# A change to a kernel

A Trainium2 kernel in Tile. Each change is traced through the code before it is run; then its result is given, and at the end why.

## The inputs

From the reference program:

~~~python
D_MODEL = 1024
BATCH = 1
SEQ = 512
DEPTH = 2
HEAD_DIM = 64
BRANCH_WIDTH = D_MODEL // 4
N_HEADS = BRANCH_WIDTH // HEAD_DIM
N_BRANCHES = 5
DIFF_QK_DIM = HEAD_DIM // 2
DIL_PATTERNS = ((128, 1), (512, 4), (2048, 16))
S5_GROUP = 16
S5_GROUPS = BRANCH_WIDTH // S5_GROUP
S5_STATE = 64
S5_DT_MIN = 1e-3
S5_DT_MAX = 1e-1
CMP_BLOCK = 32
CMP_STRIDE = 16
CMP_HIDDEN = 256
SLC_BLOCK = 64
N_SELECT = 16
WINDOW = 512
MEM_LEN = 256
MEM_HEADS = 4
ROPE_THETA = 10000.0
Q_BLOCK = 128
G_BLOCK = 64
RMS_EPS = 1e-6
NEG_INF = -1e30
FORCE_SCORE = 1e9
IN_SIZES = (BRANCH_WIDTH, BRANCH_WIDTH, BRANCH_WIDTH, BRANCH_WIDTH,
            BRANCH_WIDTH, BRANCH_WIDTH, BRANCH_WIDTH, BRANCH_WIDTH,
            BRANCH_WIDTH, BRANCH_WIDTH,
            BRANCH_WIDTH, HEAD_DIM, HEAD_DIM, HEAD_DIM, HEAD_DIM, HEAD_DIM, HEAD_DIM,
            3 * N_HEADS, BRANCH_WIDTH,
            MEM_HEADS * HEAD_DIM, MEM_HEADS * HEAD_DIM)
IN_COLS = sum(IN_SIZES)
~~~

The reference program's inputs, by name, type and shape:

~~~text
x: float32 [1, 512, 1024]
mem: float32 [1, 256, 1024]
norm_g: float32 [2, 1024]
w_in: float32 [2, 1024, 3980]
diff_lambda: float32 [2, 4, 32]
diff_subln_g: float32 [2, 64]
s5_lambda_re: float32 [2, 16, 64]
s5_lambda_im: float32 [2, 16, 64]
s5_log_dt: float32 [2, 16]
s5_b_re: float32 [2, 16, 64, 16]
s5_b_im: float32 [2, 16, 64, 16]
s5_c_re: float32 [2, 16, 16, 64]
s5_c_im: float32 [2, 16, 16, 64]
s5_d: float32 [2, 16, 16]
w_glu: float32 [2, 256, 512]
b_glu: float32 [2, 512]
nsa_pe: float32 [2, 2, 32, 64]
nsa_w1: float32 [2, 2, 2048, 256]
nsa_w2: float32 [2, 2, 256, 64]
mem_norm_g: float32 [2, 1024]
w_mem_kv: float32 [2, 1024, 512]
w_merge: float32 [2, 1024, 5120]
b_merge: float32 [2, 5120]
w_branch: float32 [2, 5, 256, 1024]
w_out: float32 [2, 1024, 1024]
final_g: float32 [1024]
~~~

## The kernel

This version passes the check below. Parts that the changes do not touch are left out, as marked.

~~~python
import math
from contextlib import ExitStack
import numpy as np
import concourse.bass as bass
import concourse.tile as tile
from concourse import mybir
F32 = mybir.dt.float32
F32R = mybir.dt.float32r
AF = mybir.ActivationFunctionType
ALU = mybir.AluOpType
AX = mybir.AxisListType
L = 2
D = 1024
S = 512
KD = D // 128
BW = 256
HD = 64
NH = 4
MEM = 256
EPS = 1e-6
NEG = -1e30
# ... lines 22 to 29 stand in the diff
RG = {'acc': 3, 'sc': 3, 'o': 2}
AL = {'pt': 'sc', 'ms': 'sc'}
CPACE = 800
SPARE = 1
LAT = 100
# ... lines 35 to 38 left out
RANK = {'att': 1, 'cmp': 1, 'rec': 2, 'ch': 3, 'proj': 4, 'trunk': 5, 'mem': 6}
# ... lines 40 to 49 left out
_OFF = dict(zip(_NAMES, np.concatenate([[0], np.cumsum(_SIZES)[:-1]]).tolist()))
_TURN = np.arange(64).reshape(2, 2, 16).transpose(1, 0, 2).reshape(64)
def _unit_columns():
    u = {}
    ar = np.arange
    for n in ("a_q", "a_k", "a_v", "a_z", "b_v", "b_z", "c_u", "c_z", "d_z", "e_q", "e_z"):
        for i in range(2):
            u[f"{n}{i}"] = _OFF[n] + 128 * i + ar(128)
# ... lines 58 to 61 left out
    u["dk1"] = np.concatenate([_OFF["d_kc"] + ar(64), _OFF["d_vc"] + ar(64)])
    u["dv"] = np.concatenate([_OFF["d_vs"] + ar(64), _OFF["d_vw"] + ar(64)])
    return u
_WIN = _unit_columns()
_UIDX = {n: i for i, n in enumerate(_WIN)}
# ... lines 67 to 76 left out
_COLS = {}
_NCOL = 0
def _add_col(name, n):
    global _NCOL
    _COLS[name] = (_NCOL, n)
    _NCOL += n
for _l in range(L):
    _add_col(f"norm_g{_l}", 8)
    _add_col(f"mem_g{_l}", 8)
# ... lines 86 to 92 stand in the diff
_add_col("li", 16)
_add_col("ldt", 16)
_NKEEP = _NCOL
_NCONST = 906
for _l in range(L):
    _add_col(f"dl{_l}", 128)
def _layouts(p):
    f = np.float32
    def kmaj(w):
        k, m = w.shape[0] // 128, w.shape[1]
        return np.ascontiguousarray(w.reshape(k, 128, m).transpose(1, 0, 2).reshape(128, k * m))
# ... lines 104 to 111 stand in the diff
        cols[:, o:o + n] = a
    for l in range(L):
        w_in = p["w_in"][l]
        for n, c in _WIN.items():
# ... lines 116 to 119 left out
        for n in range(5):
            for j in range(2):
                w = p["w_branch"][l, n][:, 512 * j:512 * j + 512].reshape(2, 128, 4, 128).transpose(1, 2, 0, 3)
                wu[l, _UIDX[f"branch{2 * n + j}"]] = w.reshape(128, 1024)
# ... lines 124 to 128 left out
        for kv in range(2):
            w1 = kmaj(p["nsa_w1"][l, kv]).reshape(128, 16, 256)
            for j in range(4):
                wu[l, _UIDX[f"cmp{kv * 4 + j}"]] = w1[:, 4 * j:4 * j + 4].reshape(128, 1024)
            w2 = p["nsa_w2"][l, kv]
            w2u[l, :, 128 * kv:128 * kv + 128] = kmaj(w2 if kv else w2[:, _TURN])
            pe = p["nsa_pe"][l, kv].reshape(16, 128).T
# ... lines 136 to 154 stand in the diff
    put("li", p["s5_lambda_im"].reshape(16, 128).T)
    put("ldt", np.repeat(p["s5_log_dt"].reshape(16, 2), 64, axis=1).T)
    def rope_tables(half):
        inv = (f(10000.0) ** (-np.arange(half, dtype=f) / f(half))).astype(f)
        ang = (np.arange(S, dtype=f)[:, None] * inv[None, :]).astype(f).astype(np.float64)
# ... lines 160 to 167 left out
    dist = 384 + pq - np.arange(S)[None, :]
    causal = np.where(dist >= 0, 0.0, NEG).astype(f)
    mult = ((dist >= 0) & (dist <= 128)) * 1 + ((dist >= 0) & (dist % 4 == 0) & (dist <= 512)) * 1 + ((dist >= 0) & (dist % 16 == 0)) * 1
# ... lines 171 to 173 left out
    consts = np.zeros((128, _NCONST), f)
    consts[:, 0:512] = causal
    consts[:, 512:640] = cm.reshape(128, 128)
# ... lines 177 to 180 left out
    for g in range(2):
        consts[:8, 770 + 4 * g:774 + 4 * g] = (r >> g)[:, None] == np.arange(4)[None, :]
    consts[:8, 778:906] = (r & 1)[:, None] == (np.arange(128) // 64)[None, :]
    return {
# ... lines 185 to 191 stand in the diff
class _Engine:
    def __init__(self, eng, ready, clock, per, fixed):
        self.eng, self.ready, self.clock, self.per, self.fixed = eng, ready, clock or self, per, fixed
        self.now = 0.0
    def __getattr__(self, name):
        def call(out, *args, **kw):
# ... lines 198 to 204 left out
            if self.eng is not None:
                getattr(self.eng, name)(out, *args, **kw)
        return call
    def cost(self, name, n, out, args):
        return self.fixed + n * (165 if ALU.pow in args else self.per * (1.5 if name == "tensor_tensor_scan" else 1))
# ... lines 210 to 215 left out
class _Queue(_Engine):
    moved = 0.0
    def dma_start(self, out, src):
        self.now = max(self.now, self.clock.now, self.ready.get(src.tensor.name, 0.0)) + (480 if out.shape[0] == 128 else 650)
        self.moved = max(self.moved, self.now + 680) + math.prod(out.shape) * 4 / 360
        self.ready[out.tensor.name] = self.moved + 920
        if self.eng is not None:
            self.eng.dma_start(out, src)
class _Later:
    def __init__(self, eng, ops):
        self.eng, self.ops = eng, ops
# ... lines 227 to 231 left out
class _Streams:
    def __init__(self, clock):
        self.clock, self.alive = clock, []
    def start(self, gen, rank):
        s = _Stream(gen, rank)
        at = next((i for i, x in enumerate(self.alive) if x.rank > rank), len(self.alive))
# ... lines 238 to 268 left out
        self.free = [(0.0, i) for i in range(count)]
    def take(self, name, dt=F32):
        yield lambda: self.free
        t, i = self.free.pop(0)
        yield t
        x = self.pool.tile([128, self.width], dt, tag=f"{self.tag}{i}", name=name)
        self.held[x.tensor.name] = i
        return x
    def give(self, x, when=0.0):
        self.free.append((when, self.held.pop(x.tensor.name)))
        self.free.sort()
class _Arena(_Ring):
# ... lines 281 to 283 left out
    def room(self, n, spare=0):
        def cond():
            if len(self.free) - self.asked < n + spare:
                return False
            self.asked += n
            return True
        return cond
# ... lines 291 to 297 left out
def _trace(ctx, tc, A, plan):
# ... lines 299 to 302 left out
    T = _Tensor(None if dry else nc.tensor, ready, None, 0.42, 0)
    V = _Engine(None if dry else nc.vector, ready, T, 1.042, 68)
    AC = _Engine(None if dry else nc.scalar, ready, T, 0.834, 90)
    G = _Engine(None if dry else nc.gpsimd, ready, T, 2.39, 30)
    SY = _Queue(None if dry else nc.sync, ready, T, 0, 450)
    streams = _Streams(T)
    spawn = streams.start
# ... lines 310 to 314 left out
    dr = pool("spill", space=bass.MemoryType.DRAM)
    psum = pool("psum", space=PS)
    uid = [0]
    def nm(s):
        uid[0] += 1
        return f"{s}_{uid[0]}"
    arena = _Arena(work, NSLOT)
# ... lines 322 to 324 left out
    def take(ring, dt=F32):
        return rings[AL.get(ring, ring)].take(nm(ring), dt)
    def give(ring, x, when=0.0):
        r = rings[AL.get(ring, ring)]
        if x.tensor.name not in r.held:
            r = next(y for y in rings.values() if x.tensor.name in y.held)
        r.give(x, when)
    def slot(s, dt=F32):
        arena.asked -= 1
        t, i = arena.free.pop(0)
        x = work.tile([128, 512], dt, tag=f"slot{i}", name=nm(s))
        arena.held[x.tensor.name] = i
        return x
    def slots(n, s, dt=F32R):
        return [slot(s, dt) for _ in range(n)]
    def free(*ts):
        for t in ts:
            if isinstance(t, (list, tuple)):
                free(*t)
            else:
                arena.give(t, T.now)
    def at(*ts):
        return max(at(*t) if isinstance(t, (list, tuple)) else ready.get(t.tensor.name, 0.0) for t in ts)
    def small(w, tag, dt=F32):
        return sm.tile([128, w], dt, tag=tag, name=nm(tag), bufs=8 if w <= 16 else 2)
    R = {}
    def need(*keys):
        return lambda: all(k in R for k in keys)
    def join(*ss):
        return lambda: all(s.done for s in ss)
# ... lines 355 to 358 left out
    ident = cst[:, 640:768]
# ... lines 360 to 363 left out
    def col(name, i=0, n=1):
        o, _ = _COLS[name]
        return cols[:, o + i:o + i + n]
    def split(hi, lo, src, eng=None):
# ... lines 368 to 371 left out
    def weights_in():
        for i, key in enumerate(plan):
            yield need(("memT", 0)) if i >= AHEAD else need(("x", min(i // 2, 2)))
            name, l, u, c, n = key
            raw = yield from take("raw")
            src = A[name][l] if u is None else A[name][l, u]
            SY.dma_start(raw[:, :n], src[:, c:c + n])
            loading.append((key, raw))
    def weights_hi():
        for key in plan:
            yield lambda: loading
            _, raw = loading.pop(0)
# ... lines 384 to 388 left out
    def weights_lo():
        for key in plan:
            yield lambda: copied
            raw, hi, lo = copied.pop(0)
# ... lines 393 to 398 left out
    def part(name, l, u, c, n=512):
        key = (name, l, u, c, n)
        if dry:
            order.append(key)
# ... lines 403 to 405 left out
            G.now += 1250
# ... lines 407 to 409 left out
        yield at(hi, lo)
# ... lines 411 to 414 left out
    def blocks(l, name, use, pace=0, after=None):
        for j in range(2):
            p = yield from part("wu", l, _UIDX[name], 512 * j)
            for i in range(4):
                c = slice(128 * i, 128 * i + 128)
                if after is not None:
# ... lines 421 to 424 left out
                yield T.now + (pace if i == 3 else 0)
    def mm3(out, a, b, start, stop):
        T.matmul(out, a[0], b[0], start=start, stop=False)
        T.matmul(out, a[0], b[1], start=False, stop=False)
# ... lines 429 to 435 stand in the diff
        scratch = slot("s5")
        ops = []
        v, g = _Later(V, ops), _Later(G, ops)
        used = [0]
        def t16(tag):
            used[0] += C16
            return scratch[:, used[0] - C16:used[0]]
        lr, li, ldt = col("lr", 0, 16), col("li", 0, 16), col("ldt", 0, 16)
        eb = t16("e")
        v.memset(eb, math.e)
        dt_ = t16("dt")
# ... lines 447 to 453 stand in the diff
        v.tensor_scalar(kk, th, 2.0 / math.pi, MAGIC, ALU.mult, ALU.add)
        v.tensor_scalar(kk, kk, MAGIC, None, ALU.subtract)
        r = t16("r")
        c1 = 1.5703125
        c2 = 4.83751296997e-4
        c3 = math.pi / 2 - c1 - float(np.float32(c2))
        v.scalar_tensor_tensor(r, kk, -c1, th, ALU.mult, ALU.add)
        v.scalar_tensor_tensor(r, kk, -float(np.float32(c2)), r, ALU.mult, ALU.add)
        v.scalar_tensor_tensor(r, kk, -c3, r, ALU.mult, ALU.add)
        m4 = t16("m4")
        v.tensor_scalar(m4, kk, 0.25, MAGIC, ALU.mult, ALU.add)
        v.tensor_scalar(m4, m4, MAGIC, -4.0, ALU.subtract, ALU.mult)
        v.tensor_add(m4, m4, kk)
        am = t16("am")
        v.tensor_scalar(am, m4, -1.0, None, ALU.mult)
        v.tensor_max(am, am, m4)
        qc, qs = t16("qc"), t16("qs")
        v.tensor_scalar(qc, am, -1.0, 1.0, ALU.mult, ALU.add)
        v.tensor_scalar(qs, am, -1.0, 2.0, ALU.mult, ALU.add)
        v.tensor_mul(qs, qs, m4)
        r2, ps, pc = t16("r2"), t16("ps"), t16("pc")
        v.tensor_mul(r2, r, r)
        v.tensor_scalar(ps, r2, 1.0 / 362880, -1.0 / 5040, ALU.mult, ALU.add)
        for c in (1.0 / 120, -1.0 / 6):
            v.tensor_mul(ps, ps, r2)
            v.tensor_scalar(ps, ps, c, None, ALU.add)
        v.tensor_mul(ps, ps, r2)
        v.tensor_mul(ps, ps, r)
        v.tensor_add(ps, ps, r)
        v.tensor_scalar(pc, r2, -1.0 / 3628800, 1.0 / 40320, ALU.mult, ALU.add)
        for c in (-1.0 / 720, 1.0 / 24, -0.5):
            v.tensor_mul(pc, pc, r2)
# ... lines 486 to 492 stand in the diff
        v.tensor_sub(cs, cs, t)
# ... lines 494 to 503 stand in the diff
        v.reciprocal(den, den)
        zr, zi = s5p["zr"], s5p["zi"]
        v.tensor_mul(zr, nr, lr)
        v.tensor_mul(t, ni, li)
        v.tensor_add(zr, zr, t)
        v.tensor_mul(zr, zr, den)
        v.tensor_mul(zi, ni, lr)
# ... lines 511 to 516 stand in the diff
        free(scratch)
    hb, hg, lam, lamsg = {}, {}, {}, {}
    def bias_params(l):
        hb[l] = cp.tile([128, 40], F32, name=f"hb{l}")
        V.tensor_scalar(hb[l], col(f"b_merge{l}", 0, 40), 0.5, None, ALU.mult)
        hg[l] = cp.tile([128, 4], F32, name=f"hg{l}")
        V.tensor_scalar(hg[l], col(f"b_glu{l}", 0, 4), 0.5, None, ALU.mult)
    def lambda_params(l):
        init = 0.8 - 0.6 * math.exp(-0.3 * l)
        pt = yield from take("tmp")
        pr = pt[:, 0:64].rearrange("p (a b) -> p a b", a=2)
        dlt = pt[:, 128:256]
        o, _ = _COLS[f"dl{l}"]
        SY.dma_start(dlt, A["cols"][:, o:o + 128])
        yield at(pt)
        dl = dlt.rearrange("p (a b c) -> p a b c", a=2, b=2)
        V.tensor_mul(pr, dl[:, :, 0, :], dl[:, :, 1, :])
        sd, eb, ex = (cp.tile([128, 2], F32, name=f"{n}{l}") for n in ("dls", "dle", "dlx"))
        V.tensor_reduce(sd, pr, AX.X, ALU.add)
        give("tmp", pt, V.now)
        V.memset(eb, math.e)
        yield V.now
        G.tensor_tensor(ex, eb, sd, ALU.pow)
        yield G.now
# ... lines 541 to 544 left out
        V.tensor_scalar(lamsg[l], col(f"subln{l}"), 1.0 - init, None, ALU.mult)
        R["lam", l] = True
    def rms_rows(ssp, n, inv, ntok=NT, ring="ms"):
# ... lines 548 to 554 left out
        pt = yield from take("ms")
# ... lines 556 to 595 left out
        AC.activation(gh[k], x, AF.Copy, scale=g)
# ... lines 597 to 599 left out
    def early_products(l):
# ... lines 601 to 603 left out
        for group in groups:
# ... lines 605 to 607 left out
            for j in range(2):
                ps = []
# ... lines 610 to 637 left out
    def make_h(l, ssp, xb):
        rep = yield from rms_rows(ssp, 4, 1.0 / D)
        hh, hl, _, used = R["g", l]
# ... lines 641 to 661 left out
    def mem_kv(l):
# ... lines 663 to 683 left out
        for k in range(KD):
            yield at(raws[k // 2], cols)
            c = slice(256 * (k % 2), 256 * (k % 2) + 256)
            raw, hi, lo, g = raws[k // 2][:, c], mh[k // 2][:, c], ml[k // 2][:, c], col(f"mem_g{l}", k)
# ... lines 688 to 711 left out
        js = []
# ... lines 713 to 724 left out
        for i in range(2):
            a = yield from take("acc")
            yield from blocks(l, f"mem{2 + i}", lambda k, w: mm3(a[:, :MEM], w, mk(k, slice(0, MEM)), k == 0, k == KD - 1))
            def put(pt, i=i):
                v = pt[:, :MEM].rearrange("p (m h d) -> p m h d", m=2, h=2)
                for mt in range(2):
                    yield from split(vv[mt][:, 2 * i:2 * i + 2, 0:64], vv[mt][:, 2 * i:2 * i + 2, 64:128], v[:, mt])
# ... lines 732 to 748 left out
        yield from blocks(l, name, use, after=after if len(made) < KD or not made[-1].done else None)
        return a
    def token_major(a, n, put, scale=None):
# ... lines 752 to 759 left out
        pt = yield from take("acc")
# ... lines 761 to 765 left out
    def values(l, name, i, out):
        a = yield from proj(l, f"{name}{i}")
        def put(pt):
            v = pt.rearrange("p (t h d) -> p t h d", t=NT, h=2)
            for j in range(2):
                vs = out[j].rearrange("p (t h c) -> p t h c", t=2, h=2)
                yield from split(vs[:, :, :, 0:64], vs[:, :, :, 64:128], v[:, 2 * j:2 * j + 2])
# ... lines 773 to 804 left out
    def blocks3(j):
        x = j % 3
        return [slice(32 * y, 32 * y + 32) for y in (x, *(y for y in range(3) if y != x))]
    def stacked3(d, t, j, second=False):
        x, y, z = blocks3(j)
        lo, hi = (y, z) if second else (z, y)
        r = slice(32 * j, 32 * j + 32)
        AC.copy(d[r], t[r])
        yield AC.now
        V.tensor_tensor(d[lo], t[r], d[r].bitcast(F32), ALU.subtract)
        for b in (x, hi):
            if b != r:
                AC.copy(d[b], t[r])
    OFF = (0, 128, 384, 768)
    def causal_exp(qk, mask, scale):
        p = yield from take("prob")
        nb, den = small(4, "nb"), small(4, "den")
# ... lines 822 to 837 left out
    def transposed(srcs):
        pt = yield from take("pt")
# ... lines 840 to 873 left out
    def proj_a(l, i, tabs):
        st, js = {}, []
# ... lines 876 to 903 left out
    def head_a(l, i, hh):
        yield need(("pa", l, i), ("lam", l))
        st, vs = R["pa", l, i]
        vv = [x.rearrange("p (t h c) -> p t h c", t=2, h=2) for x in vs]
        ps, ds = [], []
# ... lines 909 to 918 left out
        for qt in range(NT):
            n = 128 * qt + 128
            s0, s1 = (x[:, OFF[qt]:OFF[qt] + n] for x in ps)
# ... lines 922 to 944 left out
    def proj_b(l, tabs):
        js, q, k, kl, vs = [], [], [], [], [[], []]
# ... lines 947 to 986 left out
    def head_b(l, h):
# ... lines 988 to 993 left out
        p, den = yield from causal_exp(qk_stack(q, h, k[h], kl[pr]), dil, SC64)
# ... lines 995 to 1005 left out
    def proj_dk(l, tabs):
# ... lines 1007 to 1009 left out
        kk, kl = slots(2, "dkk"), slots(2, "dkl")
# ... lines 1011 to 1033 left out
    def proj_d(l, tabs):
        qn, qr, js = [], [], []
        for i in range(2):
# ... lines 1037 to 1041 left out
            def one(i=i, a=a, x=x, t=t, sw=sw, ns=ns):
# ... lines 1043 to 1048 left out
                rs = slots(2, "dqr")
# ... lines 1050 to 1057 left out
        raw = yield from take("rs")
# ... lines 1059 to 1061 left out
        def put(pt):
            v = pt.rearrange("p (t c) -> p t c", t=NT)
            for jj in range(2):
                yield from split(vs[jj][:, :, 0:64], vs[jj][:, :, 64:128], v[:, :, 64 * jj:64 * jj + 64])
# ... lines 1066 to 1071 left out
        hh, hl, _ = R["h", l]
# ... lines 1073 to 1082 left out
        pt = yield from take("acc")
# ... lines 1084 to 1090 left out
        AC.activation(gt, gt, AF.Tanh, scale=0.5)
# ... lines 1092 to 1102 left out
        AC.activation(t, t, AF.Tanh, scale=SQ2PI)
        yield AC.now
        V.scalar_tensor_tensor(dst, t, 1.0, y, ALU.add, ALU.mult)
    def compress(l):
# ... lines 1107 to 1113 left out
        for kv in range(2):
# ... lines 1115 to 1122 left out
            ps = yield from take("ms")
# ... lines 1124 to 1146 left out
            ps = yield from take("ms")
# ... lines 1148 to 1153 left out
            ps = yield from take("ms")
# ... lines 1155 to 1166 left out
            else:
# ... lines 1168 to 1174 left out
                vr = vrt[:, 0:256].rearrange("p (h d) -> p h d", h=4)
# ... lines 1176 to 1183 left out
    def compressed_d(l):
        yield need(("pd", l), ("kv", l))
        xa, kk, kl = R["dk", l]
# ... lines 1187 to 1202 left out
        mx, den = small(16, "cmx"), small(16, "cden")
# ... lines 1204 to 1207 left out
        AC.activation(p, p, AF.Exp, scale=SC64)
# ... lines 1209 to 1218 left out
        pt = yield from take("pt")
# ... lines 1220 to 1222 left out
        ch, cl = slots(2, "ch")
# ... lines 1224 to 1227 left out
    def head_d(l, h):
        yield need(("dc", l))
        ch, cl = R["dc", l]
        xa, kk, kl = R["dk", l]
# ... lines 1232 to 1235 left out
        for j in range(2):
            p, den = yield from causal_exp(qk_stack(qr, h, kk[j], kl[j]), causal, SC64)
# ... lines 1238 to 1252 left out
    def proj_e(l):
        q, js = [], []
# ... lines 1255 to 1269 left out
    def head_e(l, h):
        yield need(("pe", l), ("mem", l))
        q = R["pe", l]
        ks, kls, vm, tiles = R["mem", l]
# ... lines 1274 to 1276 left out
        nb, den = small(4, "nb"), small(4, "den")
        for g in range(2):
            s = yield from take("sc")
            for i in range(2):
                qt = 2 * g + i
                r = slice(64 * hh, 64 * hh + 64)
# ... lines 1283 to 1287 left out
            for i in range(2):
                qt = 2 * g + i
                AC.activation(p3[:, qt, :], s[:, 256 * i:256 * i + 256], AF.Exp, bias=nb[:, qt:qt + 1], scale=SC64,
                              accum_out=den[:, qt:qt + 1])
# ... lines 1292 to 1294 left out
        r = small(8, "rec")
        V.reciprocal(r[:, :4], den)
# ... lines 1297 to 1304 left out
            T.matmul(o, vm[kt][:, h, :], pl, start=False, stop=kt == 1)
            untaken(ph, pl)
        give("prob", p, T.now)
        yield from fold(o, ot, h)
# ... lines 1309 to 1327 stand in the diff
            G.tensor_tensor(x, c0, cb, ALU.mult)
            G.tensor_tensor(y, s0, sb, ALU.mult)
            G.tensor_tensor(c1, x, y, ALU.subtract)
            G.tensor_tensor(x, s0, cb, ALU.mult)
# ... lines 1332 to 1461 stand in the diff
        for yt in ys:
            gg, hi, lo = slot("gg"), slot("gh", F32R), slot("gl", F32R)
            def one(gg=gg, hi=hi, lo=lo, yt=yt):
                t = yield from take("tmp")
                yield from gelu2(gg, yt, t)
                give("tmp", t, V.now)
                yield V.now
                yield from split(hi, lo, gg)
                free(yt, gg)
            gl.append((hi, lo))
            js.append(spawn(one(), 1))
        yield join(*js)
# ... lines 1474 to 1476 left out
        for k in range(2):
            w.append((yield from part("wu", l, _UIDX["glu0"], 512 * k)))
        for i in range(2):
            tt = []
            for j in (i + 2, i):
                a = yield from take("acc")
                c = slice(128 * j, 128 * j + 128)
                for k in range(2):
                    mm3(a, (w[k][0][:, c], w[k][1][:, c]), gl[k], k == 0, k == 1)
                if j >= 2:
# ... lines 1487 to 1493 stand in the diff
            yield AC.now
            V.scalar_tensor_tensor(tt[1], tt[0], 1.0, tt[1], ALU.add, ALU.mult)
            give("tmp", tt[0], V.now)
            out.append(tt[1])
# ... lines 1498 to 1502 left out
    def merge(l, n, z, mixed, first, last):
        bps, js = [], []
        o = R["o", l, n]
        for i in range(2):
            a = yield from proj(l, f"{z}{i}")
            t = yield from take("tmp")
            hi = yield from take("bh", F32R)
            lo = yield from take("bl", F32R)
            def one(a=a, t=t, hi=hi, lo=lo, ot=o[i]):
                AC.activation(t, a, AF.Tanh, scale=0.5)
                yield AC.now
                V.scalar_tensor_tensor(t, t, 1.0, a, ALU.add, ALU.mult)
                give("acc", a, V.now)
# ... lines 1516 to 1519 left out
                give("tmp", t, V.now)
            js.append(spawn(one(), 1))
            bps.append((hi, lo))
# ... lines 1523 to 1565 left out
    def w_out(l, mhl, xres):
        more = l + 1 < L
# ... lines 1568 to 1573 left out
        xos, js = {}, []
# ... lines 1575 to 1591 left out
        def half(m, h, a, sq):
# ... lines 1593 to 1604 left out
        def finish(h, end, *js):
# ... lines 1606 to 1609 left out
            xs = [x[:, 256 * h:256 * h + 256] for x in xb]
# ... lines 1611 to 1632 left out
        if not more:
            yield arena.room(1)
            ends, ps = [end, slot("sq")], {}
# ... lines 1636 to 1658 left out
    def projections():
        for l in range(L):
            yield need(("h", l))
            tabs, which = None, None
            for b in ORDER[l]:
# ... lines 1664 to 1666 left out
                if which != (b == "a"):
# ... lines 1668 to 1671 left out
                    tabs = rope_table(int(which))
                    yield at(tabs)
                if b == "b":
                    yield from proj_b(l, tabs)
                elif b == "d":
                    yield from proj_dk(l, tabs)
                    yield from proj_d(l, tabs)
                else:
                    for i in range(2):
# ... lines 1681 to 1684 left out
                        yield from proj_a(l, i, tabs)
            free(tabs)
    jobs = []
    for l in range(L):
        for b in ORDER[l]:
            if b == "d":
                jobs.append(compressed_d(l))
            jobs += [head_a(l, h // 2, h % 2) if b == "a" else dict(b=head_b, d=head_d, e=head_e)[b](l, h) for h in range(4)]
    def attentions():
        while jobs:
            yield from jobs.pop(0)
    def compression():
        for l in range(L):
            yield need(("dk", l))
            yield from compress(l)
    def recurrences():
        yield need((AFTER["s"], 0))
        yield from s5_params()
        for l in range(L):
# ... lines 1704 to 1715 stand in the diff
        xb = slots(KD, "x", F32)
        R["g", 0] = slots(KD, "hh"), slots(KD, "hl"), set(), set()
        if EARLY[0]:
            spawn(early_products(0), 1)
        for k in range(KD):
            SY.dma_start(xb[k], xin[:, k, :])
# ... lines 1722 to 1724 left out
        SY.dma_start(cst, A["consts"])
        R["x", 2] = R["x"] = True
        tot = yield from take("gate")
        def chunk(k):
            yield at(xb[k], cols)
            yield from scaled_part(0, k, xb[k])
            yield from sumsq(xb[k], tot, k, S, AC, V)
        js = [spawn(chunk(k), 1) for k in range(KD)]
        yield join(*js)
# ... lines 1734 to 1736 left out
        for l in range(L):
            bias_params(l)
    xin = A["xT"].rearrange("p (k t) -> p k t", k=KD)
    def trunk():
        yield need(("h", 0))
        xres = xin
        for l in range(L):
            mixed, mhl = None, []
            for i, b in enumerate(MERGES[l]):
# ... lines 1746 to 1763 left out
    for _ in range(WORKERS):
# ... lines 1765 to 1786 left out
~~~

## The check

Each version is built for the chip and then run in the instruction-level simulator with its race detector on. The run must end, and the outputs must be finite and agree with the reference within bounds. A version can fail by a data race, a semaphore race, a deadlock, NaN or inf, wrong values, a read of memory that it has not written, or a refusal by the build. The simulator fills memory that was never written with NaN and refuses most reads of bytes that still belong to an earlier tile. Tile gives a tile its slot at its first write; tiles of one tag take their slots in the order in which the code first writes them, while other ready work may be reordered; a deadlock over slots is found when the kernel is built. The race detector takes semaphore waits and drains, with what follows from them, as order. Queue order serves between TensorE's matmuls and transposes, except in the row-tile case below; on another engine it does not order a compute instruction's write after an earlier compute instruction's read, whatever the distance. It also counts as data races, when nothing orders them, two engines on one PSUM bank and 32-partition quadrant, reads included; two matmuls from different row tiles of one tiling mode into one bank and quadrant; and two Pool instructions in which different Q7 cores both read or both write the same 16 partitions, the cores being counted from each operand's start partition. A wait on an engine's compute instruction covers its earlier compute instructions. Most reads of SBUF or PSUM bytes last written under another tensor's name are refused, padding included.

## Change 1, to the kernel above

~~~diff
--- before.py
+++ after.py
@@ -22,8 +22,8 @@
 NT = S // 128
 SC64 = 64.0 ** -0.5
 SC32 = 32.0 ** -0.5
-TB = 128
-NB = S // TB
+TC = 8
+NJ = S // TC
 NSLOT = 56
 NPROB = 3
 RING = {'whi': 6, 'raw': 7, 'wlo': 5, 'ph': 2, 'pl': 2, 'rs': 1, 'gate': 3, 'tmp': 4, 'bh': 2, 'bl': 2}
@@ -86,7 +86,7 @@
     _add_col(f"b_merge{_l}", 40)
     _add_col(f"b_glu{_l}", 4)
     _add_col(f"subln{_l}", 1)
-    _add_col(f"s5_d{_l}", 2)
+    _add_col(f"s5_d{_l}", 32)
     _add_col(f"pe{_l}", 32)
 _add_col("final_g", 8)
 _add_col("lr", 16)
@@ -104,8 +104,8 @@
     wu = np.empty((L, NU, 128, 1024), f)
     wdg = np.empty((L, 128, 8 * 12), f)
     w2u = np.empty((L, 128, 256), f)
-    bu = np.zeros((L, 2, 96, 4, 2, 128), f)
-    cu = np.zeros((L, 128, 2, 8, 32), f)
+    bb = np.zeros((L, 128, 2, 8, 32), f)
+    cw = np.zeros((L, 128, 4, 8, 16), f)
     cols = np.zeros((128, _NCOL), f)
     def put(name, a):
         o, n = _COLS[name]
@@ -136,19 +136,21 @@
             o, _ = _COLS[f"pe{l}"]
             for par in range(2):
                 cols[64 * kv:64 * kv + 64, o + 16 * par:o + 16 * par + 16] = pe[64 * par:64 * par + 64]
-        for s in range(8):
-            for gg in range(2):
-                g = 2 * s + gg
-                for ri, (b, c) in enumerate(((p["s5_b_re"], p["s5_c_re"]), (p["s5_b_im"], p["s5_c_im"]))):
-                    for r in range(3):
-                        bu[l, s // 4, 32 * r + 16 * gg:32 * r + 16 * gg + 16, s % 4, ri, 64 * gg:64 * gg + 64] = b[l, g].T
-                    cu[l, 64 * gg:64 * gg + 64, ri, s, 16 * gg:16 * gg + 16] = c[l, g].T
+        for i, n in enumerate(("s5_b_re", "s5_b_im", "s5_c_re", "s5_c_im")):
+            w = p[n][l] if i < 2 else p[n][l].transpose(0, 2, 1)
+            cw[l, :, i] = w.reshape(8, 128, 16).transpose(1, 0, 2)
+            if i < 2:
+                for gg in range(2):
+                    bb[l, 64 * gg:64 * gg + 64, i, :, 16 * gg:16 * gg + 16] = cw[l, 64 * gg:64 * gg + 64, i]
         put(f"norm_g{l}", p["norm_g"][l].reshape(8, 128).T)
         put(f"mem_g{l}", p["mem_norm_g"][l].reshape(8, 128).T)
         put(f"b_merge{l}", p["b_merge"][l].reshape(40, 128).T)
         put(f"b_glu{l}", p["b_glu"][l].reshape(4, 128).T)
         put(f"subln{l}", np.concatenate([p["diff_subln_g"][l]] * 2)[:, None])
-        put(f"s5_d{l}", p["s5_d"][l].reshape(2, 128).T)
+        dd = np.zeros((8, 16, 2, 16), f)
+        for q in range(16):
+            dd[:, q, :, q] = p["s5_d"][l].reshape(2, 8, 16)[:, :, q].T
+        put(f"s5_d{l}", dd.reshape(128, 32))
         put(f"dl{l}", np.broadcast_to(p["diff_lambda"][l].reshape(1, 128), (128, 128)))
     put("final_g", p["final_g"].reshape(8, 128).T)
     put("lr", p["s5_lambda_re"].reshape(16, 128).T)
@@ -185,7 +187,7 @@
         "xT": kmaj(np.ascontiguousarray(p["x"][0].T)),
         "memT": kmaj(np.ascontiguousarray(p["mem"][0].T)),
         "wu": wu, "wdg": wdg, "w2u": w2u,
-        "bu": bu.reshape(L, 2, 96, 1024), "cu": cu.reshape(L, 128, 512),
+        "bb": bb.reshape(L, 128, 512), "cw": cw.reshape(L, 128, 512),
         "cols": cols, "rope": rope.reshape(128, 2048).astype(f),
         "consts": consts, "dil": dil,
     }
@@ -429,7 +431,7 @@
         T.matmul(out, a[1], b[0], start=False, stop=stop)
     C16 = 16
     s5p = {}
-    for n in ("mag", "cs", "sn", "zr", "zi"):
+    for n in ("mag8", "c8", "s8", "zr", "zi", "ar1", "ai1", "ar2", "ai2", "ar4", "ai4"):
         s5p[n] = cp.tile([128, C16], F32, name="s5" + n)
     def s5_params():
         yield arena.room(1)
@@ -447,7 +449,8 @@
         g.tensor_tensor(dt_, eb, ldt, ALU.pow)
         u = t16("u")
         v.tensor_mul(u, lr, dt_)
-        g.tensor_tensor(s5p["mag"], eb, u, ALU.pow)
+        mag = t16("mag")
+        g.tensor_tensor(mag, eb, u, ALU.pow)
         th = t16("th")
         v.tensor_mul(th, li, dt_)
         kk = t16("kk")
@@ -486,7 +489,7 @@
             v.tensor_scalar(pc, pc, c, None, ALU.add)
         v.tensor_mul(pc, pc, r2)
         v.tensor_scalar(pc, pc, 1.0, None, ALU.add)
-        cs, sn = s5p["cs"], s5p["sn"]
+        cs, sn = t16("cs"), t16("sn")
         t = t16("t")
         v.tensor_mul(cs, pc, qc)
         v.tensor_mul(t, ps, qs)
@@ -494,10 +497,10 @@
         v.tensor_mul(sn, ps, qc)
         v.tensor_mul(t, pc, qs)
         v.tensor_add(sn, sn, t)
-        nr, ni, den = t16("nr"), t16("ni"), t16("den")
-        v.tensor_mul(nr, s5p["mag"], cs)
-        v.tensor_scalar(nr, nr, 1.0, None, ALU.subtract)
-        v.tensor_mul(ni, s5p["mag"], sn)
+        nr, ni, den = t16("nr"), s5p["ai1"], t16("den")
+        v.tensor_mul(s5p["ar1"], mag, cs)
+        v.tensor_scalar(nr, s5p["ar1"], 1.0, None, ALU.subtract)
+        v.tensor_mul(ni, mag, sn)
         v.tensor_mul(den, lr, lr)
         v.tensor_mul(t, li, li)
         v.tensor_add(den, den, t)
@@ -511,6 +514,24 @@
         v.tensor_mul(t, nr, li)
         v.tensor_sub(zi, zi, t)
         v.tensor_mul(zi, zi, den)
+        c, s, m = cs, sn, mag
+        for n in (2, 4, 8):
+            c2, s2, m2 = (s5p["c8"], s5p["s8"], s5p["mag8"]) if n == 8 else (t16("c"), t16("s"), t16("m"))
+            v.tensor_mul(c2, c, c)
+            v.tensor_mul(t, s, s)
+            v.tensor_sub(c2, c2, t)
+            v.scalar_tensor_tensor(s2, c, 2.0, s, ALU.mult, ALU.mult)
+            v.tensor_mul(m2, m, m)
+            v.tensor_mul(t, c2, c2)
+            v.tensor_mul(u, s2, s2)
+            v.tensor_add(t, t, u)
+            v.tensor_scalar(t, t, -0.5, 1.5, ALU.mult, ALU.add)
+            v.tensor_mul(c2, c2, t)
+            v.tensor_mul(s2, s2, t)
+            if n < 8:
+                v.tensor_mul(s5p[f"ar{n}"], m2, c2)
+                v.tensor_mul(s5p[f"ai{n}"], m2, s2)
+            c, s, m = c2, s2, m2
         for eng, name, args in ops:
             getattr(eng, name)(*args)
             yield eng.now + 130
@@ -1309,19 +1330,16 @@
         if last_of((l, "e"), 4):
             free(tiles)
             R["o", l, 4] = [outs[l, "e", 0], outs[l, "e", 1]]
-    def s5_tables(l, half, ctt, stt, xyt):
-        ct, st = (x.rearrange("p (s t) -> p s t", s=4) for x in (ctt, stt))
+    def s5_tables(l, ctt, stt, xyt):
+        ct, st = (x.rearrange("p (s t) -> p s t", s=8) for x in (ctt, stt))
         V.memset(ct[:, :, 0:1], 1.0)
         V.memset(st[:, :, 0:1], 0.0)
-        ck, sk = small(4, "ck"), small(4, "sk")
-        o = 8 * l + 4 * half
-        V.tensor_copy(ck, s5p["cs"][:, o:o + 4])
-        V.tensor_copy(sk, s5p["sn"][:, o:o + 4])
+        ck, sk = s5p["c8"][:, 8 * l:8 * l + 8], s5p["s8"][:, 8 * l:8 * l + 8]
         n = 1
-        while n < TB:
-            xy = xyt.rearrange("p (a s t) -> p a s t", a=2, s=4)
+        while n < NJ:
+            xy = xyt.rearrange("p (a s t) -> p a s t", a=2, s=8)
             x, y = xy[:, 0, :, 0:n], xy[:, 1, :, 0:n]
-            cb, sb = ck.unsqueeze(2).to_broadcast([128, 4, n]), sk.unsqueeze(2).to_broadcast([128, 4, n])
+            cb, sb = ck.unsqueeze(2).to_broadcast([128, 8, n]), sk.unsqueeze(2).to_broadcast([128, 8, n])
             c0, s0 = ct[:, :, 0:n], st[:, :, 0:n]
             c1, s1 = ct[:, :, n:2 * n], st[:, :, n:2 * n]
             yield V.now
@@ -1332,130 +1350,172 @@
             G.tensor_tensor(y, c0, sb, ALU.mult)
             G.tensor_tensor(s1, x, y, ALU.add)
             n *= 2
-            a, b, c, s = small(4, "da"), small(4, "db"), small(4, "ck"), small(4, "sk")
-            V.tensor_mul(a, ck, ck)
-            V.tensor_mul(b, sk, sk)
-            V.tensor_sub(c, a, b)
-            V.scalar_tensor_tensor(s, ck, 2.0, sk, ALU.mult, ALU.mult)
-            V.tensor_mul(a, c, c)
-            V.tensor_mul(b, s, s)
-            V.tensor_add(a, a, b)
-            V.tensor_scalar(a, a, -0.5, 1.5, ALU.mult, ALU.add)
-            V.tensor_mul(c, c, a)
-            V.tensor_mul(s, s, a)
-            ck, sk = c, s
-        return ct, st, ck, sk
-    def s5_proj(l, i):
-        yield arena.room(14, SPARE)
+            if n < NJ:
+                a, b, c, s = small(8, "da"), small(8, "db"), small(8, "ck"), small(8, "sk")
+                V.tensor_mul(a, ck, ck)
+                V.tensor_mul(b, sk, sk)
+                V.tensor_sub(c, a, b)
+                V.scalar_tensor_tensor(s, ck, 2.0, sk, ALU.mult, ALU.mult)
+                V.tensor_mul(a, c, c)
+                V.tensor_mul(b, s, s)
+                V.tensor_add(a, a, b)
+                V.tensor_scalar(a, a, -0.5, 1.5, ALU.mult, ALU.add)
+                V.tensor_mul(c, c, a)
+                V.tensor_mul(s, s, a)
+                ck, sk = c, s
+    def s5_powers(l, xs, ys, tmp, conj):
+        for n in (1, 2, 4):
+            t = tmp.rearrange("p (b a n c) -> p b a n c", b=2, a=4, n=4)
+            t1, t2 = t[:, 0, :, 0:n], t[:, 1, :, 0:n]
+            for h in range(2):
+                ar, ai = (s5p[f"{a}{n}"][:, 8 * l + 4 * h:8 * l + 4 * h + 4].unsqueeze(2).unsqueeze(3).to_broadcast([128, 4, n, 16]) for a in ("ar", "ai"))
+                x, y = xs[h], ys[h]
+                x0, y0, x1, y1 = x[:, :, 0:n], y[:, :, 0:n], x[:, :, n:2 * n], y[:, :, n:2 * n]
+                V.tensor_tensor(t1, x0, ar, ALU.mult)
+                V.tensor_tensor(t2, y0, ai, ALU.mult)
+                V.tensor_tensor(x1, t1, t2, ALU.add if conj else ALU.subtract)
+                yield V.now - 300
+                V.tensor_tensor(t1, y0, ar, ALU.mult)
+                V.tensor_tensor(t2, x0, ai, ALU.mult)
+                V.tensor_tensor(y1, t1, t2, ALU.subtract if conj else ALU.add)
+                yield V.now - 300
+    def s5_operators(l):
+        yield arena.room(12, SPARE)
+        cwt, bbt, tmp = slots(3, "c", F32)
+        et, pt = slots(4, "e", F32), slots(4, "p", F32)
+        kkt = slot("kk")
+        SY.dma_start(cwt, A["cw"][l])
+        SY.dma_start(bbt, A["bb"][l])
+        yield at(cwt)
+        br, bi, cr, ci = (cwt[:, 128 * i:128 * i + 128].rearrange("p (s c) -> p s c", s=8) for i in range(4))
+        ev, pv_ = ([x.rearrange("p (a c t) -> p a t c", a=4, t=8) for x in y] for y in (et, pt))
+        er, ei, prr, pri = ev[:2], ev[2:], pv_[:2], pv_[2:]
+        tm = tmp[:, 0:64].rearrange("p (s c) -> p s c", s=4)
+        for h in range(2):
+            q = slice(4 * h, 4 * h + 4)
+            o = slice(8 * l + 4 * h, 8 * l + 4 * h + 4)
+            zr, zi, ar, ai = (s5p[n][:, o].unsqueeze(2).to_broadcast([128, 4, 16]) for n in ("zr", "zi", "ar1", "ai1"))
+            for d, x0, a0, x1, a1, op in ((er[h], cr, zr, ci, zi, ALU.subtract), (ei[h], cr, zi, ci, zr, ALU.add),
+                                          (prr[h], br, ar, bi, ai, ALU.subtract), (pri[h], br, ai, bi, ar, ALU.add)):
+                V.tensor_tensor(d[:, :, 0], x0[:, q], a0, ALU.mult)
+                V.tensor_tensor(tm, x1[:, q], a1, ALU.mult)
+                V.tensor_tensor(d[:, :, 0], d[:, :, 0], tm, op)
+                yield V.now - 300
+            V.tensor_scalar(ei[h][:, :, 0], ei[h][:, :, 0], -1.0, None, ALU.mult)
+        yield from s5_powers(l, er, ei, tmp, True)
+        yield at(et, bbt)
+        kp = yield from take("ms")
+        for s in range(8):
+            o = kp[32 * (s % 4):32 * (s % 4) + 32, 128 * (s // 4):128 * (s // 4) + 128]
+            T.matmul(o, bbt[:, 32 * s:32 * s + 32], er[s // 4][:, s % 4], start=True, stop=False)
+            T.matmul(o, bbt[:, 256 + 32 * s:256 + 32 * s + 32], ei[s // 4][:, s % 4], start=False, stop=True)
+        kk = kkt[:, 0:480].rearrange("p (h c) -> p h c", h=2)
+        kp2 = kp[:, 0:256].rearrange("p (h c) -> p h c", h=2)
+        V.memset(kk[:, :, 0:112], 0.0)
+        AC.copy(kk[:, :, 128:240], kp2[:, :, 16:128])
+        V.tensor_tensor(kk[:, :, 112:128], kp2[:, :, 0:16], col(f"s5_d{l}", 0, 32).rearrange("p (h c) -> p h c", h=2), ALU.add)
+        give("ms", kp, max(AC.now, V.now))
+        yield max(AC.now, V.now)
+        kd = dr.tile([128, 480], F32, name=nm("kd"))
+        SY.dma_start(kd, kkt[:, 0:480])
+        yield from s5_powers(l, prr, pri, tmp, False)
+        free(cwt, bbt, tmp, kkt)
+        yield arena.room(8)
+        m2 = slots(4, "m2", F32)
+        def place(b):
+            x = yield from take("tmp")
+            for g in range(4):
+                src = bass.AP(kd.tensor, kd.offset + (4 * (b % 2) + g) * 16 * 480 + (b // 2) * 240, [[480, 16], [16, 8], [1, 128]])
+                SY.dma_start(x[:, 128 * g:128 * g + 128], src)
+            yield at(x)
+            AC.copy(m2[b].rearrange("p (g c t) -> p g c t", g=4, t=TC), x.rearrange("p (g t c) -> p g c t", g=4, t=TC))
+            give("tmp", x, AC.now)
+        js = [spawn(place(b), RANK["rec"]) for b in range(4)]
+        m1 = slots(4, "m1", F32)
+        for i in range(4):
+            yield at(pt[i])
+            ps = yield from take("pt")
+            for a in range(4):
+                T.transpose(ps[:, 128 * a:128 * a + 128], pt[i][:, 128 * a:128 * a + 128], ident)
+            AC.copy(m1[i], ps)
+            give("pt", ps, AC.now)
+            free(pt[i])
+            yield T.now
+        yield arena.room(4)
+        ctt, stt, xyt, mgt = slots(4, "cs", F32)
+        mg = mgt.rearrange("p (s t) -> p s t", s=8)
+        V.memset(mg[:, :, 0:1], 0.0)
+        V.tensor_copy(mg[:, :, 1:NJ], s5p["mag8"][:, 8 * l:8 * l + 8].unsqueeze(2).to_broadcast([128, 8, NJ - 1]))
+        yield from s5_tables(l, ctt, stt, xyt)
+        free(xyt)
+        yield join(*js)
+        return et, m1, m2, (ctt, stt, mgt)
+    def s5_in(l, i):
+        yield arena.room(2, SPARE)
         a = yield from proj(l, f"c_u{i}")
-        u, ust, bt = slot("u"), slots(4, "us"), slots(2, "bt")
-        V.tensor_copy(u, a)
-        give("acc", a, V.now)
+        u, uc = slot("u"), slot("uc")
+        AC.copy(u.rearrange("p (s j) -> p s j", s=TC), a.rearrange("p (j s) -> p s j", s=TC)[:, ::-1, :])
+        give("acc", a, AC.now)
+        yield AC.now
+        ud = dr.tile([128, S], F32, name=nm("ud"))
+        SY.dma_start(ud, u)
+        SY.dma_start(uc.rearrange("p (g j) -> p g j", g=8), bass.AP(ud.tensor, ud.offset, [[NJ, 128], [16 * S, 8], [1, NJ]]))
+        free(u)
+        return uc
+    def s5_chunks(l, ucs, et, m1, m2, tabs):
+        ctt, stt, mgt = tabs
+        yield arena.room(4)
+        rr, ri, t1, t2 = slots(4, "r", F32)
+        yield at(ucs, m1, tabs)
+        for x, y, z, ca, cb in ((0, rr, t2, ctt, stt), (1, t1, ri, stt, ctt)):
+            ps = yield from take("ms")
+            for s in range(8):
+                for gg in range(2):
+                    g = 2 * s + gg
+                    w = m1[2 * x + s // 4][:, 128 * (s % 4) + 64 * gg:128 * (s % 4) + 64 * gg + 64]
+                    T.matmul(ps[64 * gg:64 * gg + 64, NJ * s:NJ * s + NJ], w, ucs[g // 8][:, NJ * (g % 8):NJ * (g % 8) + NJ], start=True, stop=True)
+            V.tensor_tensor(y, ps, ca, ALU.mult)
+            V.tensor_tensor(z, ps, cb, ALU.mult)
+            give("ms", ps, V.now)
+            yield T.now
+        free(m1)
         yield V.now
-        js = [spawn(stacked3(ust[j], u, j), 1) for j in range(4)]
-        def b_in(j):
-            raw = yield from take("rs")
-            SY.dma_start(raw[0:96], A["bu"][l, i][:, 512 * j:512 * j + 512])
-            yield at(raw)
-            AC.copy(bt[j][0:96], raw[0:96])
+        V.tensor_tensor(rr, rr, t1, ALU.add)
+        V.tensor_tensor_scan(rr, mgt, rr, 0.0, ALU.mult, ALU.add)
+        V.tensor_tensor(ri, ri, t2, ALU.subtract)
+        V.tensor_tensor_scan(ri, mgt, ri, 0.0, ALU.mult, ALU.add)
+        yield V.now - 300
+        V.tensor_tensor(t1, rr, stt, ALU.mult)
+        V.tensor_tensor(rr, rr, ctt, ALU.mult)
+        V.tensor_tensor(t2, ri, stt, ALU.mult)
+        V.tensor_tensor(ri, ri, ctt, ALU.mult)
+        V.tensor_tensor(rr, rr, t2, ALU.subtract)
+        V.tensor_tensor(ri, ri, t1, ALU.add)
+        free(tabs, t1, t2)
+        yield V.now
+        yield at(m2)
+        js = []
+        yield arena.room(2)
+        yts = slots(2, "y", F32)
+        def back(i, ps, yt):
+            AC.copy(yt, ps)
+            give("ms", ps, AC.now)
             yield AC.now
-            for e in range(2):
-                r, c = blocks3(2 * j + e)[1], slice(256 * e, 256 * e + 256)
-                G.tensor_tensor(bt[j][r, c], raw[r, c], bt[j][r, c].bitcast(F32), ALU.subtract)
-            give("rs", raw, G.now)
-        js += [spawn(b_in(j), 1) for j in range(2)]
+            yd = dr.tile([128, S], F32, name=nm("yd"))
+            SY.dma_start(bass.AP(yd.tensor, yd.offset, [[NJ, 128], [16 * S, 8], [1, NJ]]), yt.rearrange("p (g j) -> p g j", g=8))
+            SY.dma_start(yt, yd)
+        for i in range(2):
+            ps = yield from take("ms")
+            for g in range(8):
+                c, r, s = NJ * g, slice(64 * (g % 2), 64 * (g % 2) + 64), 4 * i + g // 2
+                T.matmul(ps[:, c:c + NJ], m2[2 * i + g // 4][:, 128 * (g % 4):128 * (g % 4) + 128], ucs[i][:, c:c + NJ], start=True, stop=False)
+                for e, x in ((et[i], rr), (et[2 + i], ri)):
+                    T.matmul(ps[:, c + 1:c + NJ], e[r, 128 * (s % 4):128 * (s % 4) + 128], x[r, NJ * s:NJ * s + NJ - 1], start=False, stop=x is ri)
+            js.append(spawn(back(i, ps, yts[i]), 1))
+            yield T.now
+        free(rr, ri, et, m2, ucs)
         yield join(*js)
-        return u, ust, bt
-    def s5_out(l):
-        yield arena.room(3)
-        craw, cz, ctm = slots(3, "c", F32)
-        SY.dma_start(craw, A["cu"][l])
-        yield at(craw)
-        cr, ci = (craw[:, 256 * i:256 * i + 256].rearrange("p (s c) -> p s c", s=8) for i in range(2))
-        czr, czi = (cz[:, 256 * i:256 * i + 256].rearrange("p (s c) -> p s c", s=8) for i in range(2))
-        tm = ctm[:, 0:256].rearrange("p (s c) -> p s c", s=8)
-        zr = s5p["zr"][:, 8 * l:8 * l + 8].unsqueeze(2).to_broadcast([128, 8, 32])
-        zi = s5p["zi"][:, 8 * l:8 * l + 8].unsqueeze(2).to_broadcast([128, 8, 32])
-        V.tensor_mul(czr, cr, zr)
-        V.tensor_mul(tm, ci, zi)
-        V.tensor_sub(czr, czr, tm)
-        yield V.now - 300
-        V.tensor_mul(czi, cr, zi)
-        V.tensor_mul(tm, ci, zr)
-        V.tensor_add(czi, czi, tm)
-        V.tensor_scalar(czi, czi, -1.0, None, ALU.mult)
-        free(craw, ctm)
-        return cz, czr, czi
-    def s5_half(l, half, u, ust, bt, cz):
-        ctt, stt, xyt = slots(3, "cs", F32)
-        ct, st, ce, se = yield from s5_tables(l, half, ctt, stt, xyt)
-        free(xyt)
-        _, czr, czi = cz
-        yield at(ctt, stt, ust, bt)
-        def b2(x):
-            return x.rearrange("p (b t) -> p b t", b=NB)
-        def chains(qs):
-            if qs[0]:
-                yield arena.room(4, SPARE)
-            rr, ri, t1, t2 = slots(4, "r", F32)
-            for q in qs:
-                s = 4 * half + q
-                cb = ct[:, q, :].unsqueeze(1).to_broadcast([128, NB, TB])
-                sb = st[:, q, :].unsqueeze(1).to_broadcast([128, NB, TB])
-                c = 256 * (q % 2)
-                vr = yield from take("ms")
-                T.matmul(vr, bt[q // 2][0:96, c:c + 128], ust[q][0:96, :], start=True, stop=True)
-                V.tensor_tensor(b2(rr), b2(vr), cb, ALU.mult)
-                V.tensor_tensor(b2(t2), b2(vr), sb, ALU.mult)
-                give("ms", vr, V.now)
-                yield V.now - 300
-                vi = yield from take("ms")
-                T.matmul(vi, bt[q // 2][0:96, c + 128:c + 256], ust[q][0:96, :], start=True, stop=True)
-                free(ust[q])
-                V.tensor_tensor(b2(t1), b2(vi), sb, ALU.mult)
-                V.tensor_tensor(b2(ri), b2(vi), cb, ALU.mult)
-                give("ms", vi, V.now)
-                yield V.now
-                G.tensor_tensor(rr, rr, t1, ALU.add)
-                G.tensor_tensor(ri, ri, t2, ALU.subtract)
-                yield G.now - 200
-                mg = s5p["mag"][:, 8 * l + s:8 * l + s + 1].to_broadcast([128, TB])
-                for b in range(NB):
-                    bs = slice(TB * b, TB * b + TB)
-                    if b:
-                        e = TB * b - 1
-                        ini = small(4, "ini")
-                        c1, s1 = ce[:, q:q + 1], se[:, q:q + 1]
-                        V.tensor_scalar(ini[:, 0:1], ri[:, e:e + 1], s1, None, ALU.mult)
-                        V.scalar_tensor_tensor(ini[:, 1:2], rr[:, e:e + 1], c1, ini[:, 0:1], ALU.mult, ALU.subtract)
-                        V.tensor_scalar(ini[:, 2:3], rr[:, e:e + 1], s1, None, ALU.mult)
-                        V.scalar_tensor_tensor(ini[:, 3:4], ri[:, e:e + 1], c1, ini[:, 2:3], ALU.mult, ALU.add)
-                        i0, i1 = ini[:, 1:2], ini[:, 3:4]
-                    else:
-                        i0 = i1 = 0.0
-                    V.tensor_tensor_scan(rr[:, bs], mg, rr[:, bs], i0, ALU.mult, ALU.add)
-                    V.tensor_tensor_scan(ri[:, bs], mg, ri[:, bs], i1, ALU.mult, ALU.add)
-                    yield V.now - 300
-                V.tensor_tensor(b2(t1), b2(rr), cb, ALU.mult)
-                V.tensor_tensor(b2(t2), b2(ri), sb, ALU.mult)
-                yield V.now
-                G.tensor_tensor(t1, t1, t2, ALU.subtract)
-                V.tensor_tensor(b2(rr), b2(rr), sb, ALU.mult)
-                V.tensor_tensor(b2(ri), b2(ri), cb, ALU.mult)
-                yield V.now
-                G.tensor_tensor(ri, rr, ri, ALU.add)
-                yield G.now
-                y = yield from take("ms")
-                r = slice(32 * q, 32 * q + 32)
-                T.matmul(y[r], czr[:, s, :], t1, start=True, stop=False)
-                T.matmul(y[r], czi[:, s, :], ri, start=False, stop=True)
-                V.scalar_tensor_tensor(u[r], u[r], col(f"s5_d{l}", half)[r], y[r], ALU.mult, ALU.add)
-                give("ms", y, V.now)
-                yield V.now - 300
-            free(rr, ri, t1, t2, bt[qs[0] // 2])
-        yield join(*[spawn(chains(qs), RANK["ch"]) for qs in ((0, 1), (2, 3))])
-        free(ctt, stt)
-        return u
+        return yts
     def s5_glu(l, ys):
         yield arena.room(8)
         gl, js = [], []
@@ -1487,7 +1547,8 @@
                     t = yield from take("tmp")
                 else:
                     t = slot("oc")
-                AC.activation(t, a, AF.Tanh if j >= 2 else AF.Identity, bias=hg[l][:, j:j + 1], scale=0.25)
+                AC.activation(t.rearrange("p (j s) -> p s j", s=TC), a.rearrange("p (s j) -> p s j", s=TC), AF.Tanh if j >= 2 else AF.Identity,
+                              bias=hg[l][:, j:j + 1], scale=0.25)
                 give("acc", a, AC.now)
                 tt.append(t)
                 yield 0
@@ -1704,12 +1765,11 @@
             yield from lambda_params(l)
         for l in range(L):
             yield need((AFTER["c"][l], l) if AFTER["c"][l][0] != "o" else ("o", l, "abcde".index(AFTER["c"][l][1])))
-            cz = yield from s5_out(l)
-            ys = []
+            ops = yield from s5_operators(l)
+            ucs = []
             for i in range(2):
-                sp = yield from s5_proj(l, i)
-                ys.append((yield from s5_half(l, i, *sp, cz)))
-            free(cz[0])
+                ucs.append((yield from s5_in(l, i)))
+            ys = yield from s5_chunks(l, ucs, *ops)
             yield from s5_glu(l, ys)
     def opening():
         yield arena.room(3 * KD)
~~~

### Trace

1. Hunks in order.
- Constants: `TC = 8`, `NJ = 64`.
- `s5_d` grows from 2 to 32 columns.
- Host arrays `bb`, `cw` (128×512 per layer) replace `bu`, `cu`; `dd` is a diagonal form of `s5_d`.
- `s5p`: eleven [128,16] tiles. `s5_params` moves `mag`, `cs`, `sn` to `scratch` and adds squarings for powers 2, 4, 8.
- `s5_tables`: 8 pairs × 64 steps, tags `da`, `db`, `ck`, `sk` at width 8.
- New `s5_powers`, `s5_operators`: 24 arena slots, PSUM ring `sc` (taken as `ms` and `pt`), ring `tmp`, DRAM tile `kd`.
- New `s5_in`: DRAM `ud`, slots `u`, `uc`.
- New `s5_chunks`: `ms` banks, scans, DRAM `yd`.
- `s5_glu`: permuted activation. `recurrences`: new call order.

2. Does `scratch` overflow? It holds 512/16 = 32 pieces. The `t16` calls are e, dt, u, mag, th, kk, r, m4, am, qc, qs, r2, ps, pc, cs, sn, t, nr, den = 19, plus 3 each for n = 2 and 4: 25 pieces, columns 0:400. The float `c2` has been consumed before the loop rebinds the name. `ar1` and `ai1` are written before `s5_operators` reads them.

3. Arena accounting. `room(12)`: 3 + 4 + 4 + 1 = 12. `room(8)`: `m2` 4 + `m1` 4. `room(4)`: four `cs`. `room(2)`: `u`, `uc`. `room(4)`: `r`; `room(2)`: `y`. Each request equals the slots taken. The peak is `et` 4 + `m1` 4 + `m2` 4 + tables 3 + `ucs` 2 + `r` 4 = 21 of 56. What other streams hold then is in lines left out.

4. `s5_powers`. `tmp` splits as 2×4×4×16 = 512. n = 1 writes t = 1 from t = 0; n = 2 writes 2:4; n = 4 writes 4:8. With t = 0 from the `d[:, :, 0]` lines, all 512 columns of each `et` and `pt` tile are written. With `ei` = −Im, `x1 = x·ar + y·ai` and `y1 = y·ar − x·ai` give the product with a; the `conj` signs agree.

5. Bank `kp`. s = 0: partitions 0:32, columns 0:128; s = 3: 96:128; s = 4: 0:32, columns 128:256; s = 7: 96:128, 128:256. All contract over 128 rows, so only column tiles differ. The `start=True` of s = 4 clears the bits of quadrant 0 after the group of s = 0 has ended, and the data stay. `AC.copy(... kp2[:, :, 16:128])` and the `V.tensor_tensor` on `kp2[:, :, 0:16]` read one bank from two engines; both touch the single tile `kp`, and Tile serializes such a pair. `kk` columns 0:112, 112:128 and 128:240 cover all 480 that go to `kd`.

6. `place`. b = 0, g = 0: offset 0; b = 3, g = 3: 7·16·480 + 240 = 54000, last element 54000 + 15·480 + 112 + 127 = 61439, the last of 128×480 = 61440. Partition (c, s′), column (t, c′) reads lag s′ + t − 7. `s5_in` stores `u` with `[:, ::-1, :]`, so s′ = 7 − s and the lag is t − s, with zeros for negative lags. The hand-built patterns are on the DRAM side, with a contiguous last dimension; the SBUF side keeps partitions in dim 0. Whether the builder pairs a [16,8,128] source with a [128,128] destination cannot be decided from the printed lines.

7. `ud` and `yd`. Element 64·p + 8192·g + j with p = 8c + s′ is row 16g + c, column 64s′ + j; the largest is 8128 + 57344 + 63 = 65535, in bounds, each named once. The DMA pairs go through DRAM pool tiles under their own names, so Tile places the completion waits. `y` returns in (t j) order and the `s5_glu` activation restores (j s).

8. State matmuls. s = 0: gg = 0 writes partitions 0:64, columns 0:64; gg = 1 writes 64:128; s = 7 columns 448:512. Each is a full 128-row, single-matmul group, and the bank is filled. `pt` holds B·a^(1+t′), matched with s′, giving a^(8−s); the output uses chunk j−1 with a^t, total lag 8 + t − s. `rr = vr·c + vi·s`, `ri = vi·c − vr·s`, and the inverse rotation follows. `mg[:, :, 0:1] = 0` restarts the 512-long scan at each pair. In `s5_tables`, n runs 1 to 32 and `xy` has t = 512/16 = 32, an exact fit; the Pool operands all start at partition 0. The arithmetic is consistent.

9. Output loop, one `ps = yield from take("ms")` per i, one [128,512] fp32 bank.
- g = 0: a 128-row matmul into columns 0:64, `start=True`; then two matmuls with `r = slice(0, 64)` into `ps[:, 1:64]`, all 128 partitions.
- g = 1: a 128-row matmul into 64:128; then `r = slice(64, 128)`: `e[64:128, 0:128]`, `x[64:128, 0:63]` into `ps[:, 65:128]`.
- g = 4: rows 0:64, columns 257:320. g = 7: rows 64:128, columns 449:512.

The accumulation bits hold: each `start=True` comes after the previous group's last matmul, and it sets the bits of its own 64 columns for the two additions.

10. Are the 64-row matmuls ordered across g? The Trainium skill, "TensorE: Matmul & The Clock Gate", states that the row tile is taken from the start partition of `lhsT` and `rhs`. So even g runs in row tile 0 and odd g in row tile 64, both with K = 64 and 128 output columns: one tiling mode, one bank, all four quadrants. The Trainium skill, "PSUM — Partial Sum Buffer", states that different row tiles may not access one bank at once, that software must synchronize them, and that disjoint columns do not help. Tile gives two TensorE instructions queue order only. The operand waits inside the loop are on ScalarE (`m2`), DMA (`ucs`) and VectorE (`et`, `rr`, `ri`), all for data produced before the loop, and the wait for the slot of `ps` comes before its first matmul, so none proves a matmul of g = 0 complete. `yield T.now` only steers the Python streams. The 128-row matmul of g = 1 stands between the pair, but it carries neither a semaphore wait on TensorE nor a drain; whether a change of mode drains the array, the Trainium skill does not say. By the rule of the check, the g = 0 and g = 1 state matmuls are an unordered pair from different row tiles in one bank.

11. Removed blocks. `chains`, `b_in` and `s5_out` take their joins with them; `join(*js)` still precedes the use of `m2` and the return of `yts`. `back` writes `yt`, sends it to `yd` and reloads it, with Tile's waits on both hops.

12. Weighing. Steps 2 to 8 close on bounds, coverage and values. A build refusal over the DMA shapes, the strided 3-D moving operand or the 63-column output would come earlier, but no printed line forces it. The row-tile pair of step 10 is present on every schedule, in layer 0 at i = 0. The run should be stopped by the race detector there, as a PSUM bank conflict between row tiles 0 and 64; a pass would need the intervening 128-row matmul to count as order.

Verdict before the run: it fails with a data race (chance of passing: 24 in 100).

### Result

The version failed with a data race.

~~~text
PsumBankConflict: PSUM bank conflict (core 0): PE WRITE(ms_1224_5217) and the earlier PE WRITE(ms_1224_5217) both use PSUM bank 2, partitions 0-31, and nothing orders them: the earlier instruction is PE instruction #2139 and engine PE is only synchronized with PE instructions through #2100. PSUM collision: two Tensor Engine matmuls from different row tiles (stationary operands at SBUF partitions 0 and 64, tiling mode 64x128) write the same PSUM bank quadrant (partitions 0-127 and 0-127) without ordering. The PE array runs different row tiles of one tiling mode concurrently; on trn2 this is NRT error 1004 (PSUM_COLLISION) at 4 or more fp32 columns per matmul and silently wrong sums at 1-2 columns.
Prior Instruction I-5220 :  PE Matmult wait:S[DVE_49]>=835 out=[dt.float32@ms_1224_5217_set+1:[[512, 128], [1, 63]]] in=[dt.float32@r_1188_5029_set:[[512, 64], [1, 63]], dt.float32@e_913_3793_set:[[512, 64], [1, 128]]] start_tensor_calc=False stop_tensor_calc=True tile_size=(64, 128) tile_position=(0, 0) 
Current Instruction I-5222 :  PE Matmult out=[dt.float32@ms_1224_5217_set+65:[[512, 128], [1, 63]]] in=[dt.float32@r_1187_5028_set+32768:[[512, 64], [1, 63]], dt.float32@e_911_3791_set+32768:[[512, 64], [1, 128]]] start_tensor_calc=False stop_tensor_calc=False tile_size=(64, 128) tile_position=(64, 0) 
~~~

## Trying a fix

Step 10 found it: `ms_1224_5217` in bank 2 takes I-5220 (g = 0, `ri`, row tile 0) and I-5222 (g = 1, `rr`, row tile 64, offset 32768 = 64·512) unordered. Giving each parity of g its own take of `ms` separates the row tiles.

~~~diff
--- before.py
+++ after.py
@@ -1498,7 +1498,5 @@
         yield arena.room(2)
         yts = slots(2, "y", F32)
-        def back(i, ps, yt):
-            AC.copy(yt, ps)
-            give("ms", ps, AC.now)
+        def back(yt):
             yield AC.now
             yd = dr.tile([128, S], F32, name=nm("yd"))
@@ -1506,12 +1504,16 @@
             SY.dma_start(yt, yd)
         for i in range(2):
-            ps = yield from take("ms")
-            for g in range(8):
-                c, r, s = NJ * g, slice(64 * (g % 2), 64 * (g % 2) + 64), 4 * i + g // 2
-                T.matmul(ps[:, c:c + NJ], m2[2 * i + g // 4][:, 128 * (g % 4):128 * (g % 4) + 128], ucs[i][:, c:c + NJ], start=True, stop=False)
-                for e, x in ((et[i], rr), (et[2 + i], ri)):
-                    T.matmul(ps[:, c + 1:c + NJ], e[r, 128 * (s % 4):128 * (s % 4) + 128], x[r, NJ * s:NJ * s + NJ - 1], start=False, stop=x is ri)
-            js.append(spawn(back(i, ps, yts[i]), 1))
-            yield T.now
+            for gg in range(2):
+                ps = yield from take("ms")
+                for g in range(gg, 8, 2):
+                    c, r, s = NJ * g, slice(64 * gg, 64 * gg + 64), 4 * i + g // 2
+                    T.matmul(ps[:, c:c + NJ], m2[2 * i + g // 4][:, 128 * (g % 4):128 * (g % 4) + 128], ucs[i][:, c:c + NJ], start=True, stop=False)
+                    for e, x in ((et[i], rr), (et[2 + i], ri)):
+                        T.matmul(ps[:, c + 1:c + NJ], e[r, 128 * (s % 4):128 * (s % 4) + 128], x[r, NJ * s:NJ * s + NJ - 1], start=False, stop=x is ri)
+                yv, pv = (z.rearrange("p (s g j) -> p s g j", g=2, j=NJ)[:, :, gg] for z in (yts[i], ps))
+                AC.copy(yv, pv)
+                give("ms", ps, AC.now)
+                yield T.now
+            js.append(spawn(back(yts[i]), 1))
         free(rr, ri, et, m2, ucs)
         yield join(*js)
~~~

Each `ms` tile now receives 64-row matmuls from one row tile only, and reuse of its bank waits for the ScalarE copy. One tile is held at a time, so the ring gains no hold-and-wait. Two copies of 4 × 64 columns fill all 512 of `yt` and read only written PSUM. The remaining risk is a fault hidden behind this one, in the `yd` round trip, the permuted activation or the values, or a shifted stream order. Chance of passing: 80 in 100.

The patched version passed the check.

The run confirms that splitting by parity of g cures the fault. The rest of the change also passes the check; the patched version was not run on a chip. Given up are the one-bank output, with four takes of `ms` in the output loop of a layer instead of two, and the spawned copy. The printed lines show no second place to mend.

## Why change 1 failed

The rule that decides is in the message and in the Trainium skill, "PSUM — Partial Sum Buffer": matmuls from different row tiles of one tiling mode need synchronization in one bank and quadrant. Queue order is not enough, and disjoint columns do not help.

Before the change the output matmuls contracted `czr[:, s, :]` and `czi[:, s, :]` over all 128 rows, so `y[r]` moved only the column tile.

Both sources give a PSUM collision on a chip from 4 columns on for row tiles that run concurrently; whether the 128-row matmul between the pair prevents it here they do not say, and neither version was run there.

The trace in hindsight. Step 11 speaks of a join of `s5_out`, which its printed lines do not have; the removed joins stood in `s5_proj` and `s5_half`. Steps 9 and 10 hold and decided it. The first result settles that the build accepts the [16,8,128] DMA source, the strided moving operand and the 63-column output, and that the checker does not count the 128-row matmul between the pair as order. The pass of the patched version bears out the values of steps 4 and 6 to 8, whose lines it keeps. Step 3 rested on left-out lines for what other streams hold. Step 5 rested on Tile serializing the two readers of `kp`; those lines stand unchanged in the patched version. The message names no layer, so layer 0 is likely rather than shown.

To carry over. When a loop slices both matmul operands at different start partitions (here 0 and 64) and writes one PSUM tile, list the tiling mode, row tile, bank and quadrants of each matmul. Two of one mode from different row tiles that meet in a bank and quadrant need a wait or an explicit drain between them, or a PSUM tile for each row tile. Disjoint columns, queue order and a full-array matmul in between do not order the pair for the checker.
